# A change to a kernel

A Trainium2 kernel in raw Bass. Each change is traced through the code before it is run; then its result is given, and at the end why.

## The inputs

From the reference program:

~~~python
D_MODEL = 1024
BATCH = 1
SEQ = 512
DEPTH = 1
DEC_BATCH = 8
DEC_SEQ = 8
PAST_LEN = 1024
PAGE_SIZE = 128
GLA_HEADS = 4
GLA_DK = 64
GLA_DV = 128
GLA_GATE_RANK = 16
GLA_TAU = 16.0
GLA_CHUNK = 64
NSA_HEADS = 8
NSA_KV_HEADS = 2
NSA_GROUP = NSA_HEADS // NSA_KV_HEADS
NSA_HD = 64
CMP_LEN = 32
CMP_STRIDE = 16
SEL_BLOCK = 64
N_SEL = 8
WINDOW = 512
NSA_QBLOCK = 128
N_EXPERTS = 32
TOP_K = 4
D_EXPERT = 1024
SWIGLU_LIMIT = 7.0
SWIGLU_ALPHA = 1.702
MOE_BLOCK = 128
RMS_EPS = 1e-6
NEG_INF = -1e30
FORCE_SCORE = 1e4
GLA_QK_WIDTH = GLA_HEADS * GLA_DK
GLA_WIDTH = GLA_HEADS * GLA_DV
NSA_WIDTH = NSA_HEADS * NSA_HD
NSA_KV_WIDTH = 2 * NSA_KV_HEADS * NSA_HD
IN_SPLITS = (GLA_QK_WIDTH, GLA_QK_WIDTH, GLA_WIDTH, GLA_WIDTH, GLA_GATE_RANK,
             NSA_WIDTH, NSA_KV_WIDTH, NSA_KV_WIDTH, NSA_KV_WIDTH, 3 * NSA_HEADS)
D_IN = sum(IN_SPLITS)
MIX_WIDTH = GLA_WIDTH + NSA_WIDTH
kernel_name = "hymba_gla_nsa_moe_adaln_step"
~~~

The reference program's inputs, by name, type and shape:

~~~text
x_prompt: float32 [1, 512, 1024]
x_sample: float32 [8, 8, 1024]
c_prompt: float32 [1, 1024]
c_sample: float32 [8, 1024]
cache_cmp: float32 [1, 80, 128, 2, 2, 64]
cache_sel: float32 [1, 80, 128, 2, 2, 64]
state_win: float32 [1, 8, 512, 2, 2, 64]
state_gla: float32 [1, 8, 4, 64, 128]
page_table: int32 [8, 8]
w_ada: float32 [1, 1024, 6144]
b_ada: float32 [1, 6144]
g_mix: float32 [1, 1024]
g_ffn: float32 [1, 1024]
w_in: float32 [1, 1024, 2856]
w_a2: float32 [1, 16, 256]
b_a: float32 [1, 256]
g_gla: float32 [1, 128]
phi_pe: float32 [1, 2, 32, 64]
phi_w: float32 [1, 2, 2048, 64]
w_out: float32 [1, 1024, 1024]
w_router: float32 [1, 1024, 32]
b_router: float32 [1, 32]
w_gate: float32 [1, 32, 1024, 1024]
b_gate: float32 [1, 32, 1024]
w_up: float32 [1, 32, 1024, 1024]
b_up: float32 [1, 32, 1024]
w_down: float32 [1, 32, 1024, 1024]
b_down: float32 [1, 32, 1024]
g_final: float32 [1024]
~~~

## The kernel

This version passes the check below. Parts that the changes do not touch are left out, as marked.

~~~python
from contextlib import ExitStack
import numpy as np
import concourse.bass as bass
from concourse import mybir
F32 = mybir.dt.float32
F32R = mybir.dt.float32r
BF16 = mybir.dt.bfloat16
I32 = mybir.dt.int32
U32 = mybir.dt.uint32
ALU = mybir.AluOpType
ACT = mybir.ActivationFunctionType
AX = mybir.AxisListType
P = 128
D = 1024
# ... lines 15 to 18 left out
TILES = [(t * P, P) for t in range(SEQ // P)] + [(SEQ, NSEQ * TS)]
NT = len(TILES)
# ... lines 21 to 24 left out
NE, TOPK, DE = 32, 4, 1024
# ... lines 26 to 44 left out
def constants():
# ... lines 46 to 62 left out
    put("eps", np.full((P, 1), EPS, np.float32))
    put("one", np.ones((P, 1), np.float32))
# ... lines 65 to 86 left out
        self.arena = ctx.enter_context(nc.sbuf_tensor("arena", [P, ARENA], F32))
# ... lines 88 to 90 left out
    def sem(self, name, carry=False):
        s = self.nc.alloc_semaphore(name=name)
        (self.carried if carry else self.sems).append(s)
        return s
# ... lines 95 to 108 left out
    def __init__(self, core, at, end, tensor=None):
# ... lines 110 to 115 left out
def linker(engine, sem, count=None):
    count = [0] if count is None else count
    def link(ins):
        count[0] += 1
        ins.then_inc(sem, 1)
        engine.wait_ge(sem, count[0])
# ... lines 122 to 125 left out
def project(core):
# ... lines 127 to 136 left out
    hTh, hTl = (core.named(name, own.at + i * KT * NTOK, KT * NTOK).rearrange("p (k n) -> p k n", k=KT)
                for i, name in enumerate(("hT_high", "hT_low")))
# ... lines 139 to 142 left out
    shiftT, scaleT = (core.named(name, own.at + i * KT * 9, KT * 9).rearrange("p (k n) -> p k n", k=KT)
                      for i, name in enumerate(("shift_columns", "scale_columns")))
    own.take(2 * KT * 9)
    gT, stat = own.take(KT), own.take(2 * NT)
    pr = core.proj_flat
    c9, cexp, junk = pr[0:9, 0:D], pr[0:9, D:2 * D], pr[:, 2 * D:3 * D]
    hT = core.named("hT_full", core.pf + 3 * D, KT * NTOK).rearrange("p (k n) -> p k n", k=KT)
    low0 = [core.named(f"first_low{i}", core.pf + at, 4 * CW).rearrange("p (k n) -> p k n", k=4)
            for i, at in enumerate((ST * DIN - 4 * CW, NT * DIN - 4 * CW))]
# ... lines 152 to 165 left out
    s_const, s_c, s_x, s_b, s_g = (core.sem(n) for n in ("const_in", "c_in", "x_in", "b_ada_in", "g_mix_in"))
# ... lines 167 to 181 left out
    s_dve, s_act = core.sem("dve_p1"), core.sem("act_p1")
    core.s_const = s_const
    core.mod_d = nc.dram_tensor("modulation", [9, 6 * D], F32).ap()
    core.s_modout = core.sem("mod_out", carry=True)
    def loads_of(c):
        return c // 3 + (0 if c % 3 == 0 else 1)
    with nc.Block() as block:
        @block.sync
        def _(sp):
# ... lines 191 to 206 left out
            for t, (t0, n) in enumerate(TILES):
                src = io["x_prompt"][0, t0:t0 + n, :] if t < ST else io["x_sample"].rearrange("b t d -> (b t) d")
                sp.dma_start(x[0:n, t, :], src).then_inc(s_x, 16)
# ... lines 210 to 243 left out
        def _(act):
            link = linker(act, s_act)
            act.wait_ge(s_c, 32)
            act.activation(cexp, c9, ACT.Exp, scale=-1.0).then_inc(s_cexp, 1)
            act.wait_ge(s_x, 16 * NT)
            act.wait_ge(s_one, 1)
            for t, (t0, n) in enumerate(TILES):
                link(act.activation(junk[0:n, :], x[0:n, t, :], ACT.Square, accum_out=stat[0:n, t:t + 1]))
            act.wait_ge(s_const, 16)
            link(act.activation(stat[:, NT:2 * NT], stat[:, 0:NT], ACT.Ln, scale=1.0 / D, bias=core.const("eps")))
            act.activation(stat[:, NT:2 * NT], stat[:, NT:2 * NT], ACT.Exp, scale=-0.5).then_inc(s_rstd, 1)
            for t, (t0, n) in enumerate(TILES):
                act.wait_ge(s_xT, t + 1)
                act.activation(hT[:, 0:4, t0:t0 + n], x_banks(t)[:, 0], ACT.Copy).then_inc(s_xTa, 1)
            def round_weights(c):
# ... lines 259 to 261 left out
                act.activation(whigh_flat[c % 2].bitcast(F32R), wflat[c % 3], ACT.Copy).then_inc(s_wh, 1)
            act.wait_ge(s_piece, 1)
            for kt in range(KT):
                if kt % (KT // 2) == 0:
                    act.wait_ge(s_first[kt // (KT // 2)], 16)
                act.activation(whigh[0][:, kt, :].bitcast(F32R), wchunk[0][:, kt, :], ACT.Copy).then_inc(s_wh0, 1)
            for kt in range(KT):
                act.wait_ge(s_full, kt + 1)
                act.activation(hTh[:, kt, 0:SEQ].bitcast(F32R), hT[:, kt, 0:SEQ], ACT.Copy).then_inc(s_hh, 1)
            round_weights(1)
            def lower(n):
                c = ORDER[n]
                act.wait_ge(s_sp, n + 1)
                act.activation(proj[0:64, ST, c * CW:c * CW + HC], ps[0:64, n % 2, 0:HC], ACT.Copy).then_inc(s_spa, 1)
            lower(0)
            for i in range(STEPS):
# ... lines 278 to 280 left out
                if i % 2 == 0:
                    act.wait_ge(s_pj, i + 1)
                    act.activation(proj[0:TILES[t][1], t, c * CW:(c + 1) * CW], ps[0:TILES[t][1], 4 + i % 4, 0:CW],
                                   ACT.Copy).then_inc(s_pja, 1)
# ... lines 285 to 287 left out
        def _(dve):
            link = linker(dve, s_dve)
            dve.memset(stat, 1.0).then_inc(s_one, 1)
# ... lines 291 to 302 left out
            for t, (t0, n) in enumerate(TILES):
                if t >= 2:
                    dve.wait_ge(s_xT, t - 1)
                dve.tensor_scalar(tmp[0:n, t % 2, :], x[0:n, t, :], stat[0:n, NT + t:NT + t + 1], None, ALU.mult
# ... lines 307 to 373 left out
        def _(pe):
# ... lines 375 to 441 left out
            def product(c, t, kt):
                t0, n = TILES[t]
                for j, (h, w) in enumerate(terms(c, kt)):
# ... lines 445 to 474 left out
def gla(core):
# ... lines 476 to 498 left out
    s_out = core.s_state_out = core.sem("state_out", carry=True)
# ... lines 500 to 504 left out
    s_atp, s_att, s_u, s_s, s_o = (core.sem(n) for n in ("att_ps", "att_ready", "upd_ps", "state_ready", "o_ps"))
    s_kb, s_ub, s_dec, s_sb = (core.sem(n) for n in ("kb_ready", "updb_ps", "stateb_decayed", "stateb_ready"))
    s_osb, s_sq, s_ssq, s_er, s_gate = (core.sem(n) for n in ("o_copied", "o_squared", "o_sumsq", "r_sigmoid", "gate_ready"))
    s_dve, s_act = core.sem("dve_p2"), core.sem("act_p2")
    core.s_kvout = core.sem("kv_stored", carry=True)
    core.n_kvout = 0
# ... lines 511 to 535 left out
    with nc.Block() as block:
        @block.sync
        def _(sp):
            sp.dma_start(wa2[0:GRANK, :], io["w_a2"].rearrange("a r n -> (a r) n")).then_inc(s_wa, 16)
            with nc.allow_non_contiguous_dma(reason="256 biases, one per partition"):
# ... lines 541 to 572 left out
            sp.dma_start(io["out_5"].rearrange("a b (j e) d v -> (a b e d) j v", e=2), end_state).then_inc(s_out, 16)
            sp.wait_ge(s_sb, 2)
            sp.dma_start(io["out_9"].rearrange("a b (j e) d v -> (a e d) (b j) v", e=2),
                         ss.rearrange("p b j v -> p (b j) v")).then_inc(s_out, 16)
# ... lines 577 to 588 left out
        def _(pe):
            for t, (t0, n) in enumerate(TILES):
                at = ps[0:GRANK, 6, t0:t0 + n] if t < ST else ps[0:GRANK, 7, 0:n]
                pe.transpose(at, proj[0:n, t, C_GA:C_GA + GRANK], ident[0:n, 0:n]).then_inc(s_ga, 1)
            def features(t):
# ... lines 594 to 603 left out
                for i, c in enumerate((C_KS, C_KW, C_GQ, C_GQ + P)):
# ... lines 605 to 646 left out
            def outputs(t):
                pe.wait_ge(s_s, 2 * t + 1)
                for j in range(2):
                    for e in range(2):
                        for i, r in enumerate(half):
                            pe.matmul(out_at(t, e)[r, j, :], att[:, e, t, j, r], v_of(t, slice(0, P), 2 * j + e),
                                      start=True, stop=(2 * t + i == 0))
                    for i, r in enumerate(half):
# ... lines 655 to 659 left out
                if t % 2 == 1:
                    last.then_inc(s_o, 1)
# ... lines 662 to 688 left out
            last.then_inc(s_o, 1)
# ... lines 690 to 707 left out
        def _(act):
            link = linker(act, s_act)
            def move_queries(t):
                t0, n = TILES[t]
                act.wait_ge(s_ft, 2 * t + 1)
                for h in range(KVH):
                    for e in range(2):
                        act.activation(*queries(2 * (t % 2), t0, n, h, e), ACT.Copy).then_inc(s_fa, 1)
# ... lines 716 to 720 left out
            link(act.activation(e1, e1, ACT.Exp, scale=-1.0))
            act.activation(e1, e1, ACT.Ln, bias=core.const("one")).then_inc(s_l, 1)
# ... lines 723 to 726 left out
            act.activation(e1, cum, ACT.Exp, scale=g16).then_inc(s_e1, 1)
            act.wait_ge(s_df, 1)
            act.activation(kend, kend, ACT.Exp, scale=g16).then_inc(s_ke, 1)
            act.activation(e2, cum, ACT.Exp, scale=-g16).then_inc(s_e, 1)
            act.activation(dec[:, :, 0:8], cum[:, :, CHUNK - 1:SEQ:CHUNK], ACT.Exp, scale=g16)
            act.activation(dec[:, :, 8:16], cum[:, :, SEQ + TS - 1:NTOK:TS], ACT.Exp, scale=g16).then_inc(s_e, 1)
# ... lines 733 to 735 left out
            act.activation(kt[0:64, ST, :], kt_at(ST), ACT.Copy).then_inc(s_kt, 1)
            for p in range(2):
                act.wait_ge(s_ktp, p + 2)
                act.activation(kt[:, 2 * p:2 * p + 2, :].rearrange("p t n -> p (t n)"), ps[:, 6 + p, :], ACT.Copy).then_inc(s_kt, 1)
            act.wait_ge(s_kt, 1)
            for b in range(NSEQ):
                last = act.activation(kb[0:64, b, :], kt[0:64, ST, :], ACT.Copy, scale=core.const("seq_of")[0:64, b:b + 1])
            last.then_inc(s_kb, 1)
            act.wait_ge(s_o, 1)
            for e in range(2):
                act.activation(mix[0:64, ST, 0:512].rearrange("p (j e v) -> p e j v", j=2, e=2)[:, e], out_at(ST, e),
                               ACT.Copy).then_inc(s_osb, 1)
            for p in range(2):
                act.wait_ge(s_o, p + 2)
                for e in range(2):
                    dst = mix[:, 2 * p:2 * p + 2, 0:512].rearrange("p t (j e v) -> p e t j v", j=2, e=2)[:, e]
                    act.activation(dst, ps[:, 2 + 2 * p + e, :].rearrange("p (t j v) -> p t j v", t=2, j=2),
                                   ACT.Copy).then_inc(s_osb, 1)
        @block.vector
        def _(dve):
# ... lines 756 to 862 left out
            dve.wait_ge(s_o, 1)
# ... lines 864 to 880 left out
    core.phi = own.take(2 * GAPS * P).rearrange("p (c l n) -> p c l n", c=2, l=GAPS)
    early = own.take(SLOTS // 2 * 512).rearrange("p (u n) -> p u n", u=SLOTS // 2)
    core.pages = [early[:, i, :] for i in range(SLOTS // 2)]
    core.pe_in = own.take(P)
    core.page_no = own.take(64).bitcast(I32)
    core.r4 = own.take(2 * GH * NT).rearrange("p (a t h) -> p a t h", a=2, t=NT)
    core.s_phi, core.s_pageno = (core.sem(n, carry=True) for n in ("phi_in", "page_numbers_in"))
    core.s_page = [[core.sem(f"page_in{i}_{u}", carry=True) for u in range(2)] for i in range(SLOTS)]
# ... lines 889 to 895 left out
def compress(core):
# ... lines 897 to 900 left out
    core.kc = own.take((NSEQ + 1) * NB).rearrange("p (s n) -> p s n", n=NB)
    core.vc = own.take((NSEQ + 1) * P).rearrange("p (s n) -> p s n", n=P)
    kc, vc = core.kc, core.vc
    core.z_att = own.at
    phi, pe_in = core.phi, core.pe_in
    late = own.take(SLOTS // 2 * 512).rearrange("p (u n) -> p u n", u=SLOTS // 2)
    core.pages = pages = core.pages + [late[:, i, :] for i in range(SLOTS // 2)]
# ... lines 908 to 917 left out
    number = {x: n for n, x in enumerate(ROUNDS)}
# ... lines 919 to 942 left out
    s_norm, s_sq, s_ssq, s_ln, s_rs = (core.sem(n) for n in ("gla_normed", "gla_squared", "gla_sumsq", "gla_log", "gla_rstd"))
    r4, mix = core.r4, core.mix
    sq = own.take(2 * 512).rearrange("p (t d) -> p t d", t=2)
    with nc.Block() as block:
# ... lines 947 to 1009 left out
        def _(act):
            def copy(o, s):
                return act.activation(o, s, ACT.Copy)
            def move_half(half):
                n = subs(half)
                for g in range(4):
# ... lines 1016 to 1020 left out
                    act.activation(part[to, c, 0:n], ps[of, 4 + g, 0:n], ACT.Copy).then_inc(s_part, 1)
            def finish(half):
                for c, dst in enumerate((kc, vT)):
# ... lines 1024 to 1029 left out
                    act.activation(out, blocks, ACT.Identity, bias=pe_bias).then_inc(s_vt if c else s_kc, 1)
                    if half == 0:
                        act.activation(dst[:, NSEQ, 0:NCMP_P], whole[:, 0, c, SUB_P:SUB_P + NCMP_P], ACT.Identity,
                                       bias=pe_bias).then_inc(s_vt if c else s_kc, 1)
            for n in range(0, FIRST, 2):
                evacuate(act, n, copy).then_inc(s_tra, 1)
                if n == 6:
                    rs = r4[:, 1].rearrange("p t h -> p (t h)")
                    act.wait_ge(s_ssq, 1)
                    act.activation(rs, r4[:, 0].rearrange("p t h -> p (t h)"), ACT.Ln, scale=1.0 / DV, bias=core.const("eps")
                                   ).then_inc(s_ln, 1)
                    act.wait_ge(s_ln, 1)
                    act.activation(rs, rs, ACT.Exp, scale=-0.5).then_inc(s_rs, 1)
# ... lines 1043 to 1051 left out
        def _(dve):
# ... lines 1053 to 1067 left out
            for n in range(1, FIRST, 2):
# ... lines 1069 to 1075 left out
                if n >= 9:
                    if n == 9:
                        dve.wait_ge(s_rs, 1)
# ... lines 1079 to 1088 left out
    core.z_past = core.z1 - 4 * PAST // PAGE * 256 - 64
    top = Stack(core, core.z_past, core.z1)
    core.table = top.take(64).bitcast(I32)
    core.sel = top.take(4 * PAST // PAGE * 256).rearrange("p (u k n) -> p u k n", u=4, k=PAST // PAGE)
    core.win = core.proj[:, 0:ST, 0:SEQ // P * 256].rearrange("p u (k n) -> p u k n", k=SEQ // P)
    core.s_table = core.sem("table2_in", carry=True)
    more = core.feat.rearrange("p i n -> p (i n)")[:, GQF * NTOK:GQF * NTOK + 2 * SEQ // P * 256]
    core.more_win = more.rearrange("p (u k n) -> p u k n", u=2, k=SEQ // P)
    core.s_sel = [core.sem(f"sel_in{i}", carry=True) for i in range(HELD)]
    core.s_win = [core.sem(f"old_win_in{i}", carry=True) for i in range(HELD)]
# ... lines 1099 to 1109 left out
def load_past(core, eng, b, pages):
    cache = core.io["cache_sel"].rearrange("a n t c h d -> (a n) t (c h d)")
    old_win = core.io["state_win"].rearrange("a b (k p) c h d -> (a b) p k (c h d)", p=P)
    for k, page in enumerate(pages):
# ... lines 1114 to 1116 left out
def prompt_attention(core):
# ... lines 1118 to 1121 left out
    core.gates = own.take(NT * 24).rearrange("p (t n) -> p t n", t=NT)
    core.identb = own.take(P // 2).bitcast(BF16)
    core.maskb = own.take((P + 256 + 8 + 8 * NCMP_P) // 2).bitcast(BF16)
    core.z_samp = own.at
# ... lines 1126 to 1138 left out
    SC = HD ** -0.5
# ... lines 1140 to 1146 left out
    s_o, s_oc, s_back, s_ou = (core.sem(n) for n in ("poT_ps", "poT_copied", "po_ps", "po_used"))
# ... lines 1148 to 1150 left out
    def moved(eng, k):
# ... lines 1152 to 1154 left out
        else:
            eng.wait_ge(s_ptd, 3 * u + (0, 1, 3).index(r) + 1)
# ... lines 1157 to 1163 left out
    with nc.Block() as block:
# ... lines 1165 to 1180 left out
        def _(act):
            def copy(o, s):
                return act.activation(o, s, ACT.Copy)
            act.activation(gates[:, 0:ST, :], proj[:, 0:ST, C_NG:C_NG + 24], ACT.Exp, scale=-1.0)
            act.activation(gates[0:64, ST, :], proj[0:64, ST, C_NG:C_NG + 24], ACT.Exp, scale=-1.0).then_inc(s_ge, 1)
            def exp_cmp(u):
                act.wait_ge(s_mc, u + 1)
                for h in range(KVH):
                    last = act.activation(pc[:, u % 2, h, :], ps[:, BACK, CMP + h * NCMP_P:CMP + (h + 1) * NCMP_P], ACT.Exp,
                                          scale=SC, bias=mx[:, u % 2, h:h + 1], accum_out=su[:, u % 2, h:h + 1])
                last.then_inc(s_pc, 1)
            def exps(u, b):
                nk = keys_of(u)
                act.wait_ge(s_m[b], u + 1)
                for h in range(KVH):
                    i = 2 + 2 * b + h
                    last = act.activation(pp[:, u % 2, b, h, 0:nk], ps[:, 2 * b + h, 0:nk], ACT.Exp, scale=SC,
                                          bias=mx[:, u % 2, i:i + 1], accum_out=su[:, u % 2, i:i + 1])
                last.then_inc(s_p[b], 1)
            def copy_out(u):
                act.wait_ge(s_o, u + 1)
# ... lines 1202 to 1288 left out
        def _(pe):
# ... lines 1290 to 1332 left out
            def values(u):
# ... lines 1334 to 1349 left out
                last.then_inc(s_o, 1)
# ... lines 1351 to 1375 left out
def sample_attention(core):
# ... lines 1377 to 1385 left out
    NU, SC = NSEQ // 2, HD ** -0.5
# ... lines 1387 to 1400 left out
    core.nsa_d = nsa_d = nc.dram_tensor("nsa_rows", [KVH, GRP, NSEQ, TS, HD], F32).ap()
# ... lines 1402 to 1410 left out
    number = {x: n for n, x in enumerate(rounds)}
# ... lines 1412 to 1418 left out
    core.s_rout = s_rout = [core.sem(f"res_out{u}", carry=True) for u in range(2)]
# ... lines 1420 to 1434 left out
    with nc.Block() as block:
# ... lines 1436 to 1464 left out
        def _(act):
            def copy(o, s):
                return act.activation(o, s, ACT.Copy)
# ... lines 1468 to 1477 left out
            def exps(i):
                act.wait_ge(s_mw, i + 1)
                w, s = ws[i % 2], ss[i % 2]
                act.activation(w, w, ACT.Exp, scale=SC, bias=mx[:, i, 1:2], accum_out=su[:, i, 1:2]).then_inc(s_ew, 1)
                act.wait_ge(s_ms, i + 1)
                act.activation(s, s, ACT.Exp, scale=SC, bias=mx[:, i, 0:1], accum_out=su[:, i, 0:1]).then_inc(s_es, 1)
# ... lines 1484 to 1487 left out
            for i in range(NU):
                last = act.activation(pc[:, i, 0:NCMP_S], ps[:, O, CMP + i * NCMP_S:CMP + (i + 1) * NCMP_S], ACT.Exp, scale=SC,
                                      bias=mxc[:, i:i + 1], accum_out=suc[:, i:i + 1])
# ... lines 1491 to 1585 left out
        def _(pe):
# ... lines 1587 to 1621 left out
            def turn_weights(i):
                for r in range(4):
# ... lines 1624 to 1635 left out
                    for k, src in enumerate(srcs):
                        last = pe.transpose(ps[0:src.shape[1], T0 + n % 3, k * P:(k + 1) * P], src, ident)
                    last.then_inc(s_tr, 1)
            def values(i):
# ... lines 1640 to 1642 left out
                def group(br, terms):
                    for k, (w, v) in enumerate(terms):
# ... lines 1645 to 1650 left out
                group(0, [(pT[0:NCMP_S, 10], [vc[0:NCMP_S, 2 * i + s, :] for s in two])])
                group(1, [(pT[:, k], [past_page(core, 2 * i + s, k)[:, P:256] for s in two]) for k in range(NP)]
                      + [(pT[0:64, 8], [proj[0:64, ST, C_KS + P:C_KS + 256] for s in two])])
                group(2, [(pT[:, 12 + k], [past_window(core, 2 * i + s)[:, k, P:256] for s in two]) for k in range(NWT)]
# ... lines 1655 to 1660 left out
            for i in range(NU):
                for b, slot in enumerate((KSF, KWF)):
# ... lines 1663 to 1685 left out
    core.xg = own.take(D)
    core.row_of, core.weight_of = own.take(NSLOT).bitcast(I32), own.take(NSLOT)
    core.tokens, core.none = own.take(1).bitcast(I32), own.take(1).bitcast(I32)
    core.blocks = own.take(NSLOT + 5).bitcast(I32)
    core.eye, core.unit = own.take(P), own.take(1)
    core.s_xg = core.sem("rows_gathered", carry=True)
# ... lines 1692 to 1709 left out
    pool.indirect_dma_start(core.xg, None, core.h2_d, bass.IndirectOffsetOnAxis(ap=core.tokens.bitcast(U32), axis=0),
                            bounds_check=NTOK - 1, oob_is_err=False).then_inc(core.s_xg, 16)
def output_and_router(core):
# ... lines 1713 to 1716 left out
    core.gate2 = own.take(2 * D).rearrange("p (w n) -> p w n", w=2)
    core.z_moe = own.at
# ... lines 1719 to 1721 left out
    core.w, core.mats, core.s_w = expert_weights(core)
    late = Stack(core, core.z_late, ARENA - N_SPLIT)
    core.at_row = at_row = late.take(NT * TOPK * P).rearrange("p (t j r) -> p t j r", t=NT, j=TOPK)
    core.at_over = at_over = late.take(NT * TOPK * 2 * OVER).rearrange("p (t j w k) -> p t j w k", t=NT, j=TOPK, w=2)
    core.tabf = late.take(NSLOT)
    core.oh = oh = late.take(NT * TOPK * NE).rearrange("p (t j e) -> p t j e", t=NT, j=TOPK)
    core.starts = late.take(NT * TOPK * NE).rearrange("p (t j e) -> p t j e", t=NT, j=TOPK)
    core.wn, core.over, core.one4, core.first, core.oidx = (
        late.take(NT * TOPK).rearrange("p (t j) -> p t j", t=NT) for _ in range(5))
    core.ostart, core.token, core.slots = late.take(NE), late.take(NT), late.take(OVER)
# ... lines 1732 to 1735 left out
    gffn, br, junk = own.take(D), own.take(NE), own.take(D)
# ... lines 1737 to 1740 left out
    stat = own.take(2 * NT)
# ... lines 1742 to 1768 left out
    begin = [gffn, junk, h2[:, 1, :], gffn, h2[:, 0, :]]
    core.h2_d = nc.dram_tensor("h2_rows", [NTOK, D], F32).ap()
    core.ffn_d = nc.dram_tensor("ffn_rows", [NTOK, D], F32).ap()
    core.bias_d = nc.dram_tensor("bias_parts", [NE, D // BQ, 3, 2, BQ], BF16).ap()
    (s_w, s_wo, s_b, s_rt, s_exps, s_exd, s_mt, s_mta, s_mtd, s_yp, s_res, s_rs, s_h, s_hd, s_hd1, s_htp, s_ht, s_lp,
# ... lines 1774 to 1778 left out
    s_dve, s_act, s_pool = core.sem("dve_p6"), core.sem("act_p6"), core.sem("pool_p6")
    s_x, s_first = [core.sem(f"x_again_in{t}") for t in range(NT)], core.sem("first_rows_ready")
# ... lines 1781 to 1789 left out
    core.s_begun = core.sem("begin_out", carry=True)
    with nc.Block() as block:
        @block.sync
        def _(sp):
# ... lines 1794 to 1801 left out
            def load_x(t):
                t0, n = TILES[t]
                src = io["x_prompt"][0, t0:t0 + n, :] if t < ST else io["x_sample"].rearrange("b t d -> (b t) d")
                sp.dma_start(x[0:n, t, :], src).then_inc(s_x[t], 16)
# ... lines 1806 to 1821 left out
            for i, name in enumerate(("b_gate", "b_up")):
# ... lines 1823 to 1827 left out
            for t, (t0, n) in enumerate(TILES):
# ... lines 1829 to 1869 left out
        def _(pe):
# ... lines 1871 to 1916 left out
            def ranks(t):
# ... lines 1918 to 1927 left out
                for i, (w, q) in enumerate(terms):
# ... lines 1929 to 1985 left out
        def _(act):
            link = linker(act, s_act)
            for t, (t0, n) in enumerate(TILES):
                act.wait_ge(s_mt, t + 1)
                act.activation(mixT[:, 0:4, t0:t0 + n], ps[:, 2 * (t % 2), 0:4 * n].rearrange("p (k n) -> p k n", k=4),
                               ACT.Copy).then_inc(s_mta, 1)
            def preload():
                link(act.activation(dummy, core.const("one"), ACT.Ln))
            def rows_T(t):
                n = TILES[t][1]
                act.wait_ge(s_htp, t + 1)
                act.activation(h2T[:, :, 0:n].rearrange("p (a k) n -> p a k n", a=2),
                               ps[:, 0:2, 0:4 * n].rearrange("p a (k n) -> p a k n", k=4), ACT.Copy).then_inc(s_ht, 1)
            def weights(t):
                n = TILES[t][1]
                act.wait_ge(s_nv, t + 1)
                act.activation(wt[0:n, t, :], v8[0:n, t, 0:TOPK], ACT.Exp, bias=nv0[0:n, t:t + 1],
                               accum_out=wsum[0:n, t:t + 1]).then_inc(s_ew, 1)
            preload()
            for t, (t0, n) in enumerate(TILES):
                if t == ST:
                    act.wait_ge(s_yp, NT)
                    act.activation(junk[0:n, 512:1024], ps[64:64 + n, 4, :], ACT.Copy).then_inc(s_upper, 1)
# ... lines 2009 to 2011 left out
                link(act.activation(junk[0:n, :], x[0:n, t, :], ACT.Square, accum_out=stat[0:n, t:t + 1]))
                link(act.activation(stat[0:n, NT + t:NT + t + 1], stat[0:n, t:t + 1], ACT.Ln,
                                    scale=1.0 / D, bias=core.const("eps")[0:n, :]))
                act.activation(stat[0:n, NT + t:NT + t + 1], stat[0:n, NT + t:NT + t + 1], ACT.Exp,
                               scale=-0.5).then_inc(s_rs, 1)
                if t >= 1:
                    weights(t - 1)
                if t == 2:
                    act.wait_ge(s_bd, 48)
                    act.activation(bsplit[0:THREE, :].bitcast(F32R), bdown[0:THREE, :], ACT.Copy).then_inc(s_bs, 1)
                if t < NT - 1:
                    preload()
            def copy_shares(t0, n, src, count):
                act.wait_ge(s_expwT, count)
                act.activation(expwT[0:THREE, t0:t0 + n].bitcast(F32R), src, ACT.Copy).then_inc(s_expwa, 1)
            def begin_read(t):
# ... lines 2028 to 2036 left out
                act.activation(begin[t][0:n, :], ps[0:n, bank:bank + 2, :].rearrange("p b n -> p (b n)"),
                               ACT.Copy).then_inc(s_bga, 1)
# ... lines 2039 to 2047 left out
        def _(dve):
            link = linker(dve, s_dve)
            link(dve.memset(ones, 1.0))
            dve.tensor_copy(beforeb, core.const("before"))
            dve.tensor_copy(onesb, bcast(core.const("one")[:, 0], 1, P)).then_inc(s_wb, 1)
            dve.tensor_copy(ek[:, 0:NE], core.const("iota_e"))
            dve.tensor_copy(core.eye, ident)
            dve.tensor_copy(core.unit, core.const("one"))
# ... lines 2056 to 2065 left out
            for t, (t0, n) in enumerate(TILES):
# ... lines 2067 to 2116 left out
            for t, (t0, n) in enumerate(TILES):
# ... lines 2118 to 2127 left out
                if who:
                    dve.tensor_tensor(hh[:, 0:512], ps[0:n, 4, :], ex[0:n, who, 0, 0:512], ALU.mult)
                    dve.wait_ge(s_upper, 1)
                    link(dve.tensor_tensor(hh[:, 512:1024], junk[0:n, 512:1024], ex[0:n, who, 0, 512:1024], ALU.mult))
# ... lines 2132 to 2134 left out
                dve.wait_ge(s_x[t], 16)
# ... lines 2136 to 2141 left out
                dve.wait_ge(s_rs, t + 1)
                link(dve.scalar_tensor_tensor(hh, x[0:n, t, :], stat[0:n, NT + t:NT + t + 1], ex[0:n, who, 2, :],
# ... lines 2144 to 2171 left out
            one = slice(0, 1)
            link(dve.tensor_tensor(cmpk[one], bcast(oend[one, :], 1, OVER), bcast(core.const("iota_k")[one, 0:OVER], 2, NE),
                                   ALU.is_le))
            link(dve.tensor_reduce(ek[one, NE:NSLOT], cmpk[one], AX.X, ALU.add))
            link(dve.tensor_scalar(ek[one, NE:NSLOT], ek[one, NE:NSLOT], float(NE - 1), None, ALU.min))
            for i in range(5):
                link(dve.tensor_scalar(ek[one, NSLOT + i:NSLOT + i + 1], oend[one, NE - 1:NE], float(NE - i), None, ALU.add))
            dve.tensor_copy(core.blocks[one, :], ek[one, :])
# ... lines 2180 to 2187 left out
    core.moe = Stack(core, 0, words, core.named("expert_buffers", core.z_moe, words))
    w = core.moe.take(LANDING * QK * D).rearrange("p (s k n) -> p s k n", s=LANDING, k=QK)
    core.moe.end = LANDING * QK * D + 5 * D
    core.z_late = core.z_moe + core.moe.end
# ... lines 2192 to 2198 left out
def experts(core):
# ... lines 2200 to 2205 left out
    xh, xl, ah, al = (split[:, n_split - (4 - i) * KT * P:n_split - (3 - i) * KT * P] for i in range(4))
    at = [core.z_moe + core.moe.at]
    def own(name, words):
        start = at[0]
        at[0] += (words + 7) // 8 * 8
        assert at[0] <= core.z_late
        return core.named(name, start, words)[:, 0:words]
    ident, one = core.eye, core.unit
    w, s_w = core.w, core.s_w
    bias = own("block_biases", 512 // 2).bitcast(BF16)
    ones = own("bias_ones", P // 2).bitcast(BF16)
    xg, tokens, none = core.xg, core.tokens, core.none
    sums = [own(f"wait_taken{i}", 1) for i in range(2)]
    row_out, weight_out = own("block_rows", 1).bitcast(I32), own("block_weights", 1)
    g, u, s, y = (own(name, D) for name in ("gates", "ups", "sigmoids", "weighed"))
    GB, UB, DB, TB = 0, 2, 4, 6
    s_bias = [core.sem(f"bias_in{i}") for i in range(2)]
    s_high, s_rest, s_used = (core.sem(n) for n in ("quarters_rounded", "quarters_split", "quarters_used"))
    s_xg = core.s_xg
    s_ones, s_rowo, s_xtp, s_xh, s_xt = (core.sem(n) for n in (
        "ones_ready", "weights_taken", "xT_ps", "xT_rounded", "xT_split"))
    s_g, s_u, s_sig, s_a, s_atp, s_ah, s_at = (core.sem(n) for n in (
        "gate_read", "up_read", "sigmoid", "act_ready", "aT_ps", "aT_rounded", "aT_split"))
    s_y, s_yo, s_t = core.sem("down_read"), core.sem("rows_added"), core.sem("swiglu_part")
    s_tok = core.sem("tokens_taken")
    s_ob, s_tab, s_dve = core.sem("overflow_ps"), core.sem("overflow_table"), core.sem("dve_p7")
    s_over = core.sem("overflow_placed")
    dve_count = [0]
    x, gate2, iota, eps = core.x, core.gate2, core.const("iota_p"), core.const("eps")
    f = Stack(core, core.z_late, ARENA - N_SPLIT).take(NT * D).rearrange("p (t d) -> p t d", t=NT)
# ... lines 2236 to 2247 stand in the diff
    def first_of(prev):
        return 8 + 12 * prev
    def landed(j, prev):
        quarter = j + (0 if prev is None else 8)
        number = j if prev is None else first_of(prev) + j
        return w[:, quarter % LANDING], quarter, number
    def used_blocks(eng, n=4):
        return [eng.value_load(blocks[0:1, NSLOT + i:NSLOT + i + 1], min_val=NE - i, max_val=NSLOT - i)
                for i in range(n)]
    with nc.Block() as block:
        @block.sync
        def _(sp):
            def expert(k):
                return sp.value_load(blocks[0:1, bass.ds(k, 1)], min_val=0, max_val=NE - 1)
            def biases(m, e, used):
                if used is not None:
                    sp.wait_ge(s_used, used)
                for c in range(2):
                    r0 = bias_row(m, c)
                    sp.dma_start(bias[r0:r0 + 3, :].rearrange("a (q n) -> a q n", q=2),
                                 core.bias_d[bass.ds(e, 1), 2 * c:2 * c + 2, :, m, :].rearrange("e q a n -> (e a) q n")
                                 ).then_inc(s_bias[m], 16)
            def quarters(m, e, prev, c):
                for q in range(4):
                    sp.wait_ge(s_rest, 12 * prev + c + q + 9 - LANDING)
                    load_quarter(core, sp, e, m, q, (8 + c + q) % LANDING)
            e = expert(0)
            biases(0, e, None)
            biases(1, e, None)
            for q in range(2, 4):
                sp.wait_ge(s_rest, q - 1)
                load_quarter(core, sp, e, 1, q, q - 2)
            def step(k, prev):
                free = 1 if is_zero(prev) else 12 * prev
                e = expert(k)
                biases(0, e, free)
                biases(1, e, free)
                quarters(0, e, prev, 0)
                e = expert(k)
                quarters(1, e, prev, 4)
                e = expert(prev)
                quarters(2, e, prev, 8)
            nb, nb1 = used_blocks(sp, 2)
            step(1, 0)
            with sp.Fori(2, nb) as k:
                step(k, k - 1)
            e = expert(nb1)
            quarters(2, e, nb1, 0)
            sp.wait_ge(s_yo, 16 * nb1)
            for t in FINAL:
                t0, n = TILES[t]
# ... lines 2299 to 2307 stand in the diff
        @block.gpsimd
        def _(pool):
            nb, nb1, nb2, nb3 = used_blocks(pool)
            def take_waits(sem, n):
                if not is_zero(n):
                    pool.wait_ge(sem, n)
                pool.tensor_tensor(sums[s_sum.index(sem)], one, one, ALU.add).then_inc(sem, 1)
            def gather(k):
                pool.wait_ge(s_xg, 16 * k)
                pool.tensor_tensor(tokens, core.row_of[:, bass.ds(k, 1)], none, ALU.add).then_inc(s_tok, 1)
                pool.wait_ge(s_tok, k)
                pool.wait_ge(s_xtp, k)
                take_waits(s_sum[0], k - 1)
                gather_rows(core, pool)
            def take_row(n, done):
                if not is_zero(done):
                    pool.wait_ge(s_yo, 16 * done)
                pool.tensor_tensor(row_out, core.row_of[:, bass.ds(done, 1)], none, ALU.add).then_inc(s_rowo, 1)
                pool.tensor_tensor(weight_out, core.weight_of[:, bass.ds(done, 1)], none.bitcast(F32), ALU.add).then_inc(s_rowo, 1)
            def add_rows(n, done):
                pool.wait_ge(s_rowo, 2 * n)
                pool.wait_ge(s_y, n)
                take_waits(s_sum[1], done)
                pool.indirect_dma_start(core.ffn_d, bass.IndirectOffsetOnAxis(ap=row_out.bitcast(U32), axis=0), y, None,
                                        bounds_check=NTOK - 1, oob_is_err=False, compute_op=ALU.add).then_inc(s_yo, 16)
            for k in range(1, 4):
                gather(k)
            take_row(1, 0)
            add_rows(1, 0)
            pool.wait_ge(s_tab, 1)
            with pool.Fori(4, nb) as k:
# ... lines 2339 to 2346 left out
        def _(pe):
            def start_with_bias(m, n, bank):
                pe.wait_ge(s_bias[m], 32 * n)
                for c in range(2):
                    r0 = bias_row(m, c)
                    pe.matmul(ps[:, bank + c, :], ones[r0:r0 + 3, :], bias[r0:r0 + 3, :], start=True, stop=False)
# ... lines 2353 to 2406 left out
            def overflow():
                pe.wait_ge(s_over, 1)
                for t, (t0, n) in enumerate(TILES):
# ... lines 2410 to 2444 left out
        def _(act):
            def high_part(j, prev):
# ... lines 2447 to 2450 left out
                act.activation(high[:, j % RING_Q].bitcast(F32R), v, ACT.Copy).then_inc(s_high, 1)
            def rounded(dst, sem):
                act.activation(dst.bitcast(F32R), ps[:, TB:TB + 2, :].rearrange("p b n -> p (b n)"), ACT.Copy).then_inc(sem, 1)
# ... lines 2454 to 2459 left out
            def sigmoid(k):
# ... lines 2461 to 2463 left out
                act.activation(s, g, ACT.Sigmoid, scale=ALPHA).then_inc(s_sig, 1)
            def weigh(n, done, used):
# ... lines 2466 to 2469 left out
                act.activation(y, ps[:, DB:DB + 2, :].rearrange("p b n -> p (b n)"), ACT.Copy, scale=weight_out
                               ).then_inc(s_y, 1)
            high_part(0, None)
            rows_T(0)
            for j in range(1, 6):
                high_part(j, None)
            nb, nb1, nb2, _ = used_blocks(act)
            high_part(6, None)
            sigmoid(0)
            high_part(7, None)
            for j in range(2):
                high_part(j, 0)
            rows_T(1)
            for j in range(2, 4):
                high_part(j, 0)
            def step(k, prev, last=False):
                for j in range(4, 8):
                    high_part(j, prev)
                sigmoid(k)
                acts_T(k)
                for j in range(8, 12):
                    high_part(j, prev)
                if not last:
                    rows_T(k + 1)
                for j in range(3):
                    high_part(j, k)
                weigh(k, prev, first_of(prev) + 12)
                high_part(3, k)
            step(1, 0)
            with act.Fori(2, nb1) as k:
                step(k, k - 1)
            step(nb1, nb2, last=True)
            acts_T(nb)
# ... lines 2503 to 2524 stand in the diff
            def rest_part(j, prev):
                v, _, number = landed(j, prev)
                dve.wait_ge(s_high, number + 1)
                dve.tensor_tensor(rest[:, j % RING_Q].bitcast(F32R), v, high[:, j % RING_Q], ALU.subtract).then_inc(s_rest, 1)
            def rest_T(hi, lo, sem, n, out):
                dve.wait_ge(sem, n)
                dve.tensor_tensor(lo.bitcast(F32R), ps[:, TB:TB + 2, :].rearrange("p b n -> p (b n)"), hi, ALU.subtract).then_inc(out, 1)
            def read_gate(k, used):
                dve.wait_ge(s_used, used)
                if is_zero(k):
                    dve.wait_ge(core.s_begun, 16 * ST)
                else:
                    dve.wait_ge(s_a, k)
                dve.tensor_scalar(g, ps[:, GB:GB + 2, :].rearrange("p b n -> p (b n)"), LIMIT, None, ALU.min).then_inc(s_g, 1)
            def read_up(k, used):
                dve.wait_ge(s_used, used)
                if not is_zero(k):
                    dve.wait_ge(s_atp, k)
                dve.tensor_scalar(u, ps[:, UB:UB + 2, :].rearrange("p b n -> p (b n)"), -LIMIT, LIMIT, ALU.max, ALU.min
                                  ).then_inc(s_u, 1)
            def activate(k):
                dve.wait_ge(s_u, k + 1)
                dve.scalar_tensor_tensor(u, u, 1.0, g, ALU.add, ALU.mult).then_inc(s_t, 1)
                dve.wait_ge(s_t, k + 1)
                dve.wait_ge(s_sig, k + 1)
                dve.tensor_tensor(u, u, s, ALU.mult).then_inc(s_a, 1)
            rest_part(0, None)
            rest_T(xh, xl, s_xh, 1, s_xt)
            for j in range(1, 6):
                rest_part(j, None)
# ... lines 2555 to 2569 left out
                    rest_part(j, prev)
                read_gate(k, at + 4)
                if is_zero(prev):
                    dve.wait_ge(s_ob, 1)
                    write_table(core, dve, linker(dve, s_dve, dve_count), NE, NSLOT, DB).then_inc(s_tab, 1)
                rest_part(7, prev)
                rest_T(ah, al, s_ah, k, s_at)
                for j in range(8, 11):
                    rest_part(j, prev)
                read_up(k, at + 8)
                activate(k)
                rest_part(11, prev)
                if not last:
                    rest_T(xh, xl, s_xh, k + 2, s_xt)
                for j in range(4):
                    rest_part(j, k)
            step(1, 0)
            with dve.Fori(2, nb1) as k:
                step(k, k - 1)
            step(nb1, nb2, last=True)
            rest_T(ah, al, s_ah, nb, s_at)
            link = linker(dve, s_dve, dve_count)
            def fold(t):
                n = TILES[t][1]
                dve.wait_ge(s_f[t], 16)
                link(dve.tensor_tensor(f[0:n, t, :], f[0:n, t, :], gate2[0:n, int(t == ST), :], ALU.mult))
                dve.tensor_tensor(x[0:n, t, :], x[0:n, t, :], f[0:n, t, :], ALU.add).then_inc(s_part, 1)
            dve.wait_ge(s_rowo, 2 * nb)
            link(dve.tensor_copy(rowf, row_out))
            for t, (t0, n) in enumerate(TILES):
# ... lines 2600 to 2610 stand in the diff
                dve.scalar_tensor_tensor(f[0:n, t, :], x[0:n, t, :], stat[0:n, NT + t:NT + t + 1], gfin[0:n, :],
                                         ALU.mult, ALU.mult).then_inc(s_o, 1)
            for i, t in enumerate(FINAL):
                n = TILES[t][1]
                added = ps[0:n, BANK[t]:BANK[t] + 2, :].rearrange("p b n -> p (b n)")
                dve.wait_ge(s_last, i + 1)
                if t == ST:
                    dve.tensor_tensor(f[0:n, t, :], added, gate2[0:n, 1, :], ALU.mult).then_inc(s_read, 1)
                    dve.wait_ge(s_read, 1)
# ... lines 2620 to 2626 stand in the diff
INPUTS = ["x_prompt", "x_sample", "c_prompt", "c_sample", "cache_cmp", "cache_sel", "state_win", "state_gla",
          "page_table", "w_ada", "b_ada", "g_mix", "g_ffn", "w_in", "w_a2", "b_a", "g_gla", "phi_pe", "phi_w", "w_out",
          "w_router", "b_router", "w_gate", "b_gate", "w_up", "b_up", "w_down", "b_down", "g_final"]
KV = (2, KVH, HD)
OUTPUTS = [(1, SEQ, D), (NSEQ, TS, D), (1, 1, SEQ) + KV, (1, 1, SEQ) + KV, (1, 1, SEQ) + KV, (1, 1, GH, DK, DV),
           (1, NSEQ, TS) + KV, (1, NSEQ, TS) + KV, (1, NSEQ, SEQ) + KV, (1, NSEQ, GH, DK, DV)]
ZONE = ARENA - 22464 - NT * D - NF * NTOK
def build(nc, io, stages=None):
    with ExitStack() as ctx:
        core = Core(nc, ctx, io)
        core.x = core.take(NT * D).rearrange("p (t d) -> p t d", t=NT)
        core.mod = core.take(3 * 512).rearrange("p (b n) -> p b n", b=3)
        core.z_consts = core.top
        core.consts = core.take(N_CONST_A + N_CONST_B)
        core.pf = core.top
        core.proj_flat = core.take(NT * DIN)
        core.proj = core.proj_flat.rearrange("p (t n) -> p t n", t=NT)
        core.z0, core.z1 = core.top, core.top + ZONE
        mixed = Stack(core, core.z1, ARENA)
        core.mix = mixed.take(NT * D).rearrange("p (t d) -> p t d", t=NT)
        core.feat = mixed.take(NF * NTOK).rearrange("p (i n) -> p i n", i=NF)
        for stage in stages or STAGES:
            stage(core)
            core.stage_done()
def kernel(**inputs):
    import concourse.bacc as bacc
    from concourse.bass_utils import run_bass_kernel_spmd
    nc = bacc.Bacc("TRN2", target_bir_lowering=False, num_devices=1)
    arrays, io = {}, {}
    for name in INPUTS:
# ... lines 2657 to 2661 left out
    for i, shape in enumerate(OUTPUTS):
# ... lines 2663 to 2666 left out
~~~

## The check

Each version is built for the chip and then run in the instruction-level simulator with its race detector on. The run must end, and the outputs must be finite and agree with the reference within bounds. A version can fail by a data race, a semaphore race, a deadlock, NaN or inf, wrong values, a read of memory that it has not written, or a refusal by the build. The simulator fills memory that was never written with NaN and refuses most reads of bytes that still belong to an earlier tile. The race detector takes semaphore waits and drains, with what follows from them, as order. Queue order serves between TensorE's matmuls and transposes, except in the row-tile case below; on another engine it does not order a compute instruction's write after an earlier compute instruction's read, whatever the distance. It also counts as data races, when nothing orders them, two engines on one PSUM bank and 32-partition quadrant, reads included; two matmuls from different row tiles of one tiling mode into one bank and quadrant; and two Pool instructions in which different Q7 cores both read or both write the same 16 partitions, the cores being counted from each operand's start partition. A wait on an engine's compute instruction covers its earlier compute instructions. Most reads of SBUF or PSUM bytes last written under another tensor's name are refused, padding included.

## Change 1, to the kernel above

~~~diff
--- before.py
+++ after.py
@@ -2236,12 +2236,14 @@
     gfin, hot, junk, yg = xg, g[:, 0:NTOK], s, u
     stat, row, rowf, rowt = own("final_stat", 2 * NT), own("ln_before", 1), own("last_rows", 1), own("last_rows_by_tile", NT)
     FINAL = [ST] + list(range(ST))
-    GROUPS = [FINAL[0:3], FINAL[3:]]
+    BY_ACT = FINAL[0:2]
     BANK = {ST: GB, 0: UB, 1: TB, 2: DB, 3: GB}
     s_f = [core.sem(f"sums_in{t}") for t in range(NT)]
     s_gf, s_part, s_hot, s_yg, s_last, s_read = (core.sem(n) for n in (
         "g_final_in", "x_without_last", "last_rows_marked", "last_rows_gated", "last_rows_ps", "last_rows_read"))
-    s_x, s_rs, s_o, s_out, s_act = (core.sem(n) for n in ("x_final", "rstd3_ready", "out_ready", "out_stored", "act_p7"))
+    s_x, s_ln, s_rs, s_o, s_out, s_act = (core.sem(n) for n in (
+        "x_final", "mean_log", "rstd3_ready", "out_ready", "out_stored", "act_p7"))
+    s_gained, s_oa = core.sem("x_times_gain"), core.sem("out_by_act")
     s_sum = [core.sem("gather_allowed"), core.sem("add_allowed")]
     def bias_row(m, c):
         return 64 * m + 32 * c
@@ -2299,9 +2301,9 @@
                 sp.dma_start(f[0:n, t, :], core.ffn_d[t0:t0 + n, :]).then_inc(s_f[t], 16)
             sp.wait_ge(s_xtp, nb)
             sp.dma_start(gfin, io["g_final"].unsqueeze(0).to_broadcast([P, D])).then_inc(s_gf, 16)
-            for i, t in enumerate(FINAL):
+            for i, t in enumerate((FINAL[4], FINAL[0], FINAL[3], FINAL[1], FINAL[2])):
                 t0, n = TILES[t]
-                sp.wait_ge(s_o, i + 1)
+                sp.wait_ge(s_oa if t in BY_ACT else s_o, i // 2 + 1)
                 dst = io["out_0"][0, t0:t0 + n, :] if t < ST else io["out_1"].rearrange("b t d -> (b t) d")
                 sp.dma_start(dst, f[0:n, t, :]).then_inc(s_out, 16)
             sp.wait_ge(s_out, 16 * NT)
@@ -2503,22 +2505,22 @@
             weigh(nb, nb1, first_of(nb1) + 4)
             link = linker(act, s_act)
             link(act.activation(row, one, ACT.Ln))
-            for i, group in enumerate(GROUPS):
-                for t in group:
-                    n = TILES[t][1]
-                    act.wait_ge(s_x, FINAL.index(t) + 1)
-                    link(act.activation(junk[0:n, :], x[0:n, t, :], ACT.Square, accum_out=stat[0:n, t:t + 1]))
-                for t in group:
-                    n = TILES[t][1]
-                    last = act.activation(stat[0:n, NT + t:NT + t + 1], stat[0:n, t:t + 1], ACT.Ln, scale=1.0 / D,
-                                          bias=eps[0:n, :])
-                link(last)
-                for t in group:
-                    n = TILES[t][1]
-                    act.activation(stat[0:n, NT + t:NT + t + 1], stat[0:n, NT + t:NT + t + 1], ACT.Exp, scale=-0.5
-                                   ).then_inc(s_rs, 1)
-                if i == 0:
-                    link(act.activation(row, one, ACT.Ln))
+            for i, t in enumerate(FINAL):
+                n = TILES[t][1]
+                act.wait_ge(s_x, i + 1)
+                link(act.activation(junk[0:n, :], x[0:n, t, :], ACT.Square, accum_out=stat[0:n, t:t + 1]))
+                act.activation(stat[0:n, NT + t:NT + t + 1], stat[0:n, t:t + 1], ACT.Ln, scale=1.0 / D,
+                               bias=eps[0:n, :]).then_inc(s_ln, 1)
+            act.wait_ge(s_ln, NT)
+            for t in reversed(FINAL):
+                n = TILES[t][1]
+                act.activation(stat[0:n, NT + t:NT + t + 1], stat[0:n, NT + t:NT + t + 1], ACT.Exp, scale=-0.5
+                               ).then_inc(s_rs, 1)
+            act.wait_ge(s_rs, NT)
+            for i, t in enumerate(BY_ACT):
+                n = TILES[t][1]
+                act.wait_ge(s_gained, i + 1)
+                act.activation(f[0:n, t, :], f[0:n, t, :], ACT.Copy, scale=stat[0:n, NT + t:NT + t + 1]).then_inc(s_oa, 1)
         @block.vector
         def _(dve):
             dve.memset(ones, 1.0).then_inc(s_ones, 1)
@@ -2600,11 +2602,12 @@
                 link(dve.tensor_scalar(rowt[:, t:t + 1], rowf, float(-t0), None, ALU.add))
                 dve.tensor_scalar(hot[:, t0:t0 + n], iota[:, 0:n], rowt[:, t:t + 1], None, ALU.is_equal
                                   ).then_inc(s_hot, 1)
-            for t in FINAL[:-1]:
+            for t in FINAL[:-2]:
                 fold(t)
             dve.wait_ge(s_y, nb)
             dve.tensor_tensor(yg, y, gate2[:, 0, :], ALU.mult).then_inc(s_yg, 1)
-            fold(FINAL[-1])
+            for t in FINAL[-2:]:
+                fold(t)
             dve.wait_ge(s_part, NT)
             def finish(t):
                 n = TILES[t][1]
@@ -2620,7 +2623,10 @@
                     added = f[0:n, t, :]
                 dve.tensor_tensor(x[0:n, t, :], x[0:n, t, :], added, ALU.add).then_inc(s_x, 1)
             dve.wait_ge(s_gf, 16)
-            for i, t in enumerate(FINAL):
+            for t in BY_ACT:
+                n = TILES[t][1]
+                dve.tensor_tensor(f[0:n, t, :], x[0:n, t, :], gfin[0:n, :], ALU.mult).then_inc(s_gained, 1)
+            for i, t in enumerate(reversed(FINAL[2:])):
                 dve.wait_ge(s_rs, i + 1)
                 finish(t)
 STAGES = [project, gla, compress, prompt_attention, sample_attention, output_and_router, experts]
~~~

### Trace

1. The diff, hunk by hunk.
 - Names: `GROUPS` goes, `BY_ACT = FINAL[0:2]` comes. New semaphores are `s_ln`, `s_gained` and `s_oa`.
 - SP: the output stores run in a new tile order and wait on `s_oa` or `s_o` at `i // 2 + 1`.
 - ACT: the grouped Square/Ln/Exp becomes one loop of Square and Ln over `FINAL`, a wait on `s_ln`, the Exps in reverse order, then two Copy activations on `f` that increment `s_oa`. The second `row` preload goes.
 - DVE folds: the last two folds now follow the `yg` product.
 - DVE end: two `tensor_tensor` products `f = x * gfin` increment `s_gained`, then `finish` runs over `reversed(FINAL[2:])`.

2. Constants. `FINAL` is `[4, 0, 1, 2, 3]`, with ST = 4 and NT = 5. `BY_ACT` is `[4, 0]`, and `reversed(FINAL[2:])` is 3, 2, 1. Tile 4 has 64 rows and the others 128.

3. SP stores: does each wait name the right write?
 - i=0: tile 3, `s_o >= 1`. The first `finish` is tile 3.
 - i=1: tile 4, `s_oa >= 1`. The first ACT copy is tile 4.
 - i=2: tile 2, `s_o >= 2`. The second finish is tile 2.
 - i=3: tile 0, `s_oa >= 2`. The second ACT copy is tile 0.
 - i=4: tile 1, `s_o >= 3`. The third finish is tile 1.
 All five agree, and `s_out` still totals 16 * 5 = 80. Closed.

4. ACT statistics. Trip i=0 waits `s_x >= 1`, squares tile 4 into `junk` and `stat[0:64, 4:5]`, and `link` waits for that before Ln reads the column. Trip i=2 waits `s_x >= 3` and handles tile 1, and trip i=4 waits `s_x >= 5` and handles tile 3. The DVE adds run in `FINAL` order, so the indices match. `junk` is rewritten only after the previous linked Square has completed. Ln writes column NT + t, which no Square touches. `act.wait_ge(s_ln, NT)` covers all five Ln results before any Exp reads or overwrites them.

5. Exp order is 3, 2, 1, 0, 4, so `s_rs` 1, 2, 3 mean tiles 3, 2, 1. DVE waits `i + 1` = 1, 2, 3 and finishes 3, 2, 1. The ACT copies need tiles 4 and 0, and they follow `act.wait_ge(s_rs, NT)`, which is 5. `scale` is a `[n, 1]` fp32 SBUF pointer, and the Trainium skill (ScalarE: Activation LUTs) allows scale as a per-partition pointer operand. Closed.

6. Removed preload. The old `link(act.activation(row, one, ACT.Ln))` between the groups wrote `row` only. Nothing printed reads `row`, so no ordering is lost that the new `s_ln` wait does not replace.

7. Folds. `FINAL[:-2]` is 4, 0, 1, then `yg`, then 2 and 3. All five increment `s_part` before `dve.wait_ge(s_part, NT)`. `fold` takes `s_f[t]` per tile, so the order is free. The last product for the PE path needs `yg`, which is issued earlier than before. No cycle appears.

8. The new DVE products. The neighbouring lines are contiguous in the print:
 `dve.tensor_tensor(x[0:n, t, :], x[0:n, t, :], added, ALU.add).then_inc(s_x, 1)`
 `dve.wait_ge(s_gf, 16)`
 `dve.tensor_tensor(f[0:n, t, :], x[0:n, t, :], gfin[0:n, :], ALU.mult).then_inc(s_gained, 1)`
 Question: what orders the read of `x[4]` and `x[0]`, and the write of `f[4]`, after the earlier DVE adds?

9. Tile 4 by hand. DVE waits `s_last >= 1`, writes `f[0:64, 4, :]` with `s_read`, and waits `s_read >= 1`. It then computes `x[4] = x[4] + f[4]`, because `added = f[0:n, t, :]`, and increments `s_x` to 1. That add comes after the `s_read` instruction, so the `s_read` wait does not cover it. Tiles 0, 1, 2, 3 follow with waits `s_last >= 2` to 5 and `s_x` reaching 5. DVE then waits `s_gf >= 16` and writes `f[4]`, reading `x[4]`.

10. Can any of those waits imply the completion of the tile 4 add? `s_gf` comes from an SP DMA that waits on `s_xtp >= nb`, which belongs to the block transposes and not to these adds. `s_last` comes from PE. The bank reuse (`BANK[4]` and `BANK[3]` are both GB) calls for `s_read`, and `s_read` is raised before the add. The PE tail is left out, so a PE wait on `s_x` cannot be excluded for tile 4, though no printed need for it exists. DVE itself has no printed wait on `s_x`.

11. What the old code had: `finish(4)` followed `dve.wait_ge(s_rs, 1)`. ACT raised `s_rs` only after `s_x >= 3`, so the DVE add on tile 4 was complete before `f[4]` was rewritten. The new products stand in front of every `s_rs` wait, so that chain is gone.

12. Consequence for `f[4]`: the add reads `f[4]`, and the product writes `f[4]` later on the same DVE queue. The check states that queue order on such an engine does not order a write after an earlier read at any distance. For `x[4]` and `x[0]` it is a same-engine read after write. The Trainium skill (VectorE: DVE Perf Modes) says the DRAIN does not make that safe without a semaphore, though it also records that one intervening DVE op removed the staleness on silicon. The `f[4]` pair therefore carries the finding more firmly than the `x` pairs.

13. The other accesses to `f`. `f[0]` was read by `fold(0)`, which `s_part >= 5` covers. The ACT copy reads `f[t]` after `s_gained >= i + 1` and rewrites it in place. `gfin` is `xg`, loaded behind `s_xtp` and waited through `s_gf`. `finish(3)` reads `x[3]` after `s_rs >= 1`, which follows `s_x >= 5`. These hold.

14. Weighing. The stores, counts, Exp order and operand forms agree, and no cycle arises. The values would probably come out right in issue order. The unordered pair on `f[4]`, with `x[4]` and `x[0]` beside it, is present on every schedule unless an unprinted PE wait covers it. The forecast is a data race report on DVE against itself at the first `s_gained` product.

Verdict before the run: it fails with a data race (chance of passing: 8 in 100).

### Result

The version failed with a data race.

~~~text
RaceCondition: Single-core race (core 0)
READ(arena) without proper synchronization with prior op WRITE(arena) which is DVE instruction #1335, but this READ is only synchronized with DVE instructions through #1334.
Prior Instruction I-10176 : DVE TensorTensor wait:S[last_rows_read]>=1 out=[dt.float32@arena_set+4096:[[53200, 64], [1, 1024]]] in=[dt.float32@arena_set+4096:[[53200, 64], [1, 1024]], dt.float32@arena_set+31656:[[53200, 64], [1, 1024]]] op=AluOpType.add  update:S[x_final]++1
Current Instruction I-10186 : DVE TensorTensor wait:S[g_final_in]>=16 out=[dt.float32@arena_set+31656:[[53200, 64], [1, 1024]]] in=[dt.float32@arena_set+4096:[[53200, 64], [1, 1024]], dt.float32@routing_7034_set:[[1536, 64], [1, 1024]]] op=AluOpType.mult  update:S[x_times_gain]++1
~~~

## Trying a fix

Step 9 found this: I-10176 is the tile 4 add that raises `s_x`, DVE instruction #1335. I-10186, the first `s_gained` product, reads its 64 rows of `x` with DVE ordered only through #1334. The products need a DVE wait on `s_x`, covering `x[4]`, `x[0]` and `f[4]`.

~~~diff
--- before.py
+++ after.py
@@ -2624,4 +2624,5 @@
                 dve.tensor_tensor(x[0:n, t, :], x[0:n, t, :], added, ALU.add).then_inc(s_x, 1)
             dve.wait_ge(s_gf, 16)
+            dve.wait_ge(s_x, NT)
             for t in BY_ACT:
                 n = TILES[t][1]
~~~

The five adds raise `s_x` to `NT` without needing ACT or the products, so the wait can always end. It orders every add, with its read of `f[4]`, before both products. `finish` still waits for `s_rs`, and the ACT copies for `s_gained`. The remaining risk is a second fault in the reordered tail that the first one hid, but the stores, folds and statistics agree by count. Chance of passing: 91 in 100.

The patched version passed the check.

The run confirms that a DVE wait on `s_x` closes the race and that no second fault stood behind it; the patched version was not run on a chip. The patch cures the fault and keeps the whole change. It asks for more than each product needs: `s_x` at 1 for tile 4 and 2 for tile 0 would do. The adds are not free of ACT, as the try has it: they follow `dve.wait_ge(s_y, nb)` on the DVE queue, and ACT's last `weigh` raises `s_y`. That instruction stands before ACT's first wait on `s_x`, so no cycle arises there. That the wait can always end rests partly on the left-out PE tail.

## Why change 1 failed

The deciding rule is the check's: semaphore waits and drains give order, and the DVE queue alone orders neither a read after an earlier write nor a write after an earlier read.

In the passing kernel `finish(4)` stood behind `s_rs >= 1`, which ACT raised only after `s_x >= 3`.

On trn2, the Trainium skill (VectorE: DVE Perf Modes) says that a DRAIN does not make a same-engine read after write safe, but that one intervening DVE op removed the staleness. Four adds lie between the tile 4 add and its product, so stale data there is unlikely.

The trace in hindsight. The forecast was right. Steps 8 to 11 decided it: the new products follow the adds, `s_read` is raised too early, and the old `s_rs` chain is gone. The message confirms the boundary that step 9 drew.

Step 12 ranks the pairs in an order that the run does not bear out: it says that `f[4]` "carries the finding more firmly than the `x` pairs", but the reported pair is the read of `x[4]`. The `f[4]` pair is real and is not the one named. Step 10 left open a PE wait on `s_x` in the unprinted tail; the message shows that nothing of the kind covers the tile 4 add. The other counts hold on recount: five stores, 16 * 5 = 80, fold orders 4, 0, 1 then 2, 3. The patched version leaves neither the `x` pairs nor the `f[4]` pair unordered.

To carry over. When a read or a write on an engine other than TensorE is moved ahead of a wait on another engine's result, check whether that wait was also the only proof that the engine's own earlier, conflicting access to the same bytes had completed, and count which of its instructions the remaining waits reach.
